# A change to a kernel

A Trainium2 kernel in raw Bass. Each change is traced through the code before it is run; then its result is given, and at the end why.

## The inputs

From the reference program:

~~~python
D_MODEL = 1024
BATCH = 1
SEQ = 512
DEPTH = 1
GRID_W = 64
CTX_LEN = 256
MIX_WIDTH = D_MODEL // 2
HEAD_DIM = 64
GQA_HEADS = MIX_WIDTH // HEAD_DIM
GQA_KV_HEADS = GQA_HEADS // 4
NA_HEADS = MIX_WIDTH // HEAD_DIM
NA_WIN_ROWS = 8
NA_WIN_COLS = 16
FOURIER_WIDTH = MIX_WIDTH
FOURIER_GROUPS = 4
FOURIER_GROUP_DIM = FOURIER_WIDTH // FOURIER_GROUPS
CONV_WIDTH = MIX_WIDTH
CONV_KERNEL = 31
N_BRANCHES = 4
N_EXPERTS = 16
N_EXPERT_GROUPS = 4
EXPERTS_PER_GROUP = N_EXPERTS // N_EXPERT_GROUPS
TOP_K = 2
EXPERT_FF = D_MODEL // 2
Q_BLOCK = 128
ROPE_THETA = 10000.0
EPS = 1e-6
ATTN_SCALE = HEAD_DIM ** -0.5
GQA_Q_WIDTH = GQA_HEADS * HEAD_DIM
GQA_KV_WIDTH = GQA_KV_HEADS * HEAD_DIM
NA_WIDTH = NA_HEADS * HEAD_DIM
PROJ_SIZES = (GQA_Q_WIDTH, GQA_KV_WIDTH, GQA_KV_WIDTH, NA_WIDTH, NA_WIDTH, NA_WIDTH,
              FOURIER_WIDTH, 2 * CONV_WIDTH, N_BRANCHES * D_MODEL)
PROJ_SPLITS = tuple(int(v) for v in np.cumsum(PROJ_SIZES)[:-1])
DEPTH_2 = 2
RET_HEADS = 4
def setup_inputs(seed=0):
    out = dict(first_inputs(seed))
    for name, value in second_inputs(seed + 1).items():
        if name != "x":
            out[name + "_2"] = value
    return out
def setup_inputs(seed=0):
    import zlib
    import numpy as np
    out = dict(_drawn_inputs(seed))
    spreads = {}
    factors = {'norm1_g': 3.274,
     'q_norm_g': 8.0,
     'k_norm_g': 8.0,
     'na_rpb': 8.0,
     'conv_b': 3.572,
     'conv_norm_g': 5.69,
     'attn_norm_w_2': 2.677,
     'ret_norm_w_2': 6.888,
     'dsa_kv_norm_w_2': 8.0,
     'final_norm_w_2': 2.669}
    for name, (base, spread) in spreads.items():
        noise = np.random.default_rng([zlib.crc32(name.encode()), seed]).standard_normal(out[name].shape)
        drawn = base * np.exp(spread * noise) if base else spread * noise
        out[name] = jnp.asarray(drawn.astype(out[name].dtype))
    for name, factor in factors.items():
        out[name] = (out[name] * factor).astype(out[name].dtype)
    return out
~~~

## The kernel

This version passes the check below. Parts that the changes do not touch are left out, as marked.

~~~python
from contextlib import ExitStack
import concourse.bass as bass
from concourse import mybir
import numpy as np
F32 = mybir.dt.float32
F32R = mybir.dt.float32r
I32 = mybir.dt.int32
ALU = mybir.AluOpType
ACT = mybir.ActivationFunctionType
AX = mybir.AxisListType
P = 128
D = 1024
S = 512
C = 256
HD = 64
NK = D // P
NT = S // P
NC = C // P
UN = 512
UK = UN // P
SCALE = HD ** -0.5
# ... lines 22 to 28 left out
NHEADS = 16
KEYS = S + C
NSEL = 128
TAKEN = -3.0e38
BIG_E = 1.0e30
WIN = 127
# ... lines 35 to 46 left out
    def at(self, name, k=1):
        v = self.n.get(name, 0) + k
        for i, adds in self.frames:
            if adds.get(name, 0):
                v = i * adds[name] + v
        return v
    def next(self, name, k=1):
        v = self.at(name, k)
        self.skip(name, k)
        return v
    def skip(self, name, k=1):
        self.n[name] = self.n.get(name, 0) + k
    def loop(self, count, body):
        key = (self.key, self.loops)
        self.loops += 1
        before = dict(self.n)
        with self.eng.Fori(0, count) as i:
            self.frames.append((i, self.turns.get(key, {})))
            body(i)
            self.frames.pop()
        got = {s: v - before.get(s, 0) for s, v in self.n.items() if v != before.get(s, 0)}
        self.turns[key] = got
        for s, v in got.items():
            self.n[s] += (count - 1) * v
# ... lines 71 to 90 left out
def program(nc, t, out, turns, only_first=False):
    ctx = ExitStack()
    with ctx:
        def sb(name, shape, dt=F32):
            return ctx.enter_context(nc.sbuf_tensor(name, shape, dt))
        def flat(ap):
            return ap.rearrange("p a b -> p (a b)")
        sems = Sems(nc, ctx)
        X = sb("X", [P, NT, D])
        BIG = sb("BIG", [P, NT * D])
        hH, hL = sb("hH", [P, NK, S], F32R), sb("hL", [P, NK, S], F32R)
        aH, aL = sb("aH", [P, UK, S], F32R), sb("aL", [P, UK, S], F32R)
        W = [sb(f"W{i}", [P, UK, UN]) for i in range(2)]
# ... lines 104 to 106 left out
        G = sb("G", [P, NK, S])
        Z = sb("Z", [P, 4, S + 2 * PADT])
        F = sb("F", [P, 2, 512])
        AT = sb("AT", [P, 3 * KEYS])
        QS = [sb(f"QS{i}", [P, S]) for i in range(2)]
        KS = [sb(f"KS{i}", [P, KEYS]) for i in range(2)]
        VS = [sb(f"VS{i}", [P, KEYS // P, HD]) for i in range(2)]
        ES = [sb(f"ES{i}", [P, 14, 64]) for i in range(2)]
# ... lines 115 to 120 left out
        IDN = sb("IDN", [P, P])
# ... lines 122 to 128 left out
        MX, MXC, NM, DEN, RD = (sb(n, [P, 2]) for n in ("MX", "MXC", "NM", "DEN", "RD"))
# ... lines 130 to 133 left out
        BKP = ctx.enter_context(nc.psum_tensor("BKP", [P, 2048], F32))
        BK = [BKP[:, i * 512:(i + 1) * 512] for i in range(4)]
        SC = ctx.enter_context(nc.psum_tensor("SCP", [P, 1024], F32))
        TP = ctx.enter_context(nc.psum_tensor("TPP", [P, 1024], F32))
        OB = [BK[0][:, 0:HD], BK[1][:, 0:HD]]
        OT = [BK[0][s * HD:(s + 1) * HD, :] for s in range(2)]
        SCS = [SC[:, :], BKP[:, 1024:2048]]
        qT_d = nc.dram_tensor("qT_scratch", (NHEADS, HD, S), F32).ap()
        kT_d = nc.dram_tensor("kT_scratch", (NHEADS, HD, KEYS), F32).ap()
        v_d = nc.dram_tensor("v_scratch", (NHEADS, KEYS, HD), F32).ap()
        yT_d = nc.dram_tensor("yT_scratch", (512, S), F32).ap()
        gate_d = nc.dram_tensor("gate_scratch", (4 * NK, P, S), F32).ap()
        rpb_d = nc.dram_tensor("rpb_scratch", (8 * 15, 64, WIN), F32).ap()
        xg_d = nc.dram_tensor("xg_scratch", (NTILE * SLOTS, D), F32).ap()
        y_d = nc.dram_tensor("y_scratch", (NTILE * SLOTS, D), F32).ap()
        XN = BIG[:].rearrange("p (t d) -> p t d", t=NT)
# ... lines 150 to 155 left out
        T1, T2 = G[:, 0:4, :], G[:, 4:8, :]
        U1, U2 = BV[:, 0:4, :], BV[:, 4:8, :]
        STB = [ST[0][:], ST[1][:], XN[:, :, 256:768]]
        RPR = G[:, 4:8, :]
        OBR = [TP[:, 0:HD], TP[:, 512:512 + HD]]
# ... lines 161 to 167 stand in the diff
        MW = [W[0][:], W[1][:], G[:, 4:8, :], AT[:, 0:UK * UN].rearrange("p (k n) -> p k n", k=UK)]
        GB, GF = AT[:, 0:D], AT[:, D:2 * D]
        DG = AT[:, 2048:2304]
        VR = F[0:V_ALL, 0, 0:P]
        CWR = F[0:NTAP, 1, :]
# ... lines 173 to 187 left out
        XB = flat(ES[0][:])[:, 0:S]
# ... lines 189 to 197 left out
        SEL, QI = G[:, 0:4, :], G[:, 4:8, :]
# ... lines 199 to 228 left out
        BANKS = [f"bank_free{j}" for j in range(4)]
        @block.sync
        def _(sp):
# ... lines 232 to 236 left out
                sp.wait_ge(sems["w_lo"], T.next("w_lo"))
                if paused:
                    sp.sem_inc(sems["paused"], 1)
# ... lines 240 to 243 left out
            def load(dst, src, name):
                sp.dma_start(dst, src).then_inc(sems[name], 16)
            def row(ap, n):
                return ap.rearrange("(o n) -> o n", o=1).to_broadcast([P, n])
            def pick(ap, l):
                return ap[bass.ds(l, 1)].rearrange("a k n -> (a k) n")
# ... lines 250 to 300 left out
                sp.sem_inc(sems["paused"], 1)
                gate_unit(u, col)
            def heads(count, base, nk, bias=None, before=None, gates=None):
                def qk(h, s):
                    for r in range(2):
                        load(QS[s][r * HD:(r + 1) * HD, :], pick(qT_d, h), f"qk_landed{s}")
                        load(KS[s][r * HD:(r + 1) * HD, 0:nk], pick(kT_d, h)[:, 0:nk], f"qk_landed{s}")
                def values(h, s):
                    load(VS[s][:, 0:nk // P, :], pick(v_d, h)[0:nk, :].rearrange("(t p) d -> p t d", p=P), f"head_landed{s}")
# ... lines 310 to 318 left out
                def later(i):
                    if gates is not None:
                        next_gates(0, i * 512 + (gates + 512))
                    for s in range(2):
                        sp.wait_ge(sems["head_lo"], T.next("head_lo"))
                        sp.sem_inc(sems["paused"], 1)
# ... lines 325 to 327 left out
                    for s in range(2):
                        if bias is None:
                            T.skip("head_nm", NT)
                        else:
                            sp.wait_ge(sems["head_nm"], T.next("head_nm", NT))
                            sp.sem_inc(sems["paused"], 1)
                            bias(i * 2 + (2 + s), s)
                        sp.wait_ge(sems["head_oe"], T.next("head_oe"))
                        sp.sem_inc(sems["paused"], 1)
# ... lines 337 to 343 left out
                sp.wait_ge(sems["head_oe"], T.next("head_oe", 2))
                sp.sem_inc(sems["paused"], 1)
            def retention_head(h, s):
                if h < 2:
                    for b in range(2):
                        sp.wait_ge(sems[f"st_written{b}"], T.at(f"st_written{b}", stored(STORES_2, b, "rv" if b else "rqk")))
                        sp.sem_inc(sems["paused"], 1)
                else:
                    sp.wait_ge(sems["ret_oe"], T.next("ret_oe", NT))
                sp.sem_inc(sems["paused"], 1)
                load(QS[s][0:HD, :], pick(qT_d, h), f"head_landed{s}")
                load(KS[s][0:HD, 0:S], pick(kT_d, h)[:, 0:S], f"head_landed{s}")
                load(VS[s][:, 0:NT, :], pick(v_d, h)[0:S, :].rearrange("(t p) d -> p t d", p=P), f"head_landed{s}")
                load(flat(ES[s][:])[:, 0:S], pick(t["k_decay"], h), f"head_landed{s}")
            def after_retention(s):
                if s == 0:
                    for b in range(3):
                        sp.wait_ge(sems[f"st_written{b}"], T.next(f"st_written{b}", stored(STORES_2, b)))
                        sp.sem_inc(sems["paused"], 1)
                sp.wait_ge(sems["ret_oe"], T.next("ret_oe", NT))
# ... lines 364 to 369 stand in the diff
                gate_unit(u, 3840 + 256 * u)
            heads(8, 0, KEYS, gates=3840)
            sp.wait_ge(sems["rpb_stored"], T.at("rpb_stored", 16 * 8))
            def na_bias(h, s):
                if isinstance(h, int) and h == 0:
                    sp.wait_ge(sems["xg_zeroed"], T.next("xg_zeroed", 16 * NTILE))
                for rr in range(2):
                    src = bass.AP(rpb_d.tensor, h * (15 * 64 * WIN) + ((1 - rr) * 64 * WIN + 63),
                                  [[WIN - 1, 64], [64 * WIN, 14], [1, 64]])
                    load(ES[s][rr * 64:(rr + 1) * 64, :, :], src, f"bias_landed{s}")
# ... lines 380 to 407 left out
            def experts_weights():
                first = T.at("w_lo", 1)
# ... lines 410 to 418 left out
                for m, (n, p) in enumerate(UNITS):
                    own = n if p < 4 else n - 1
                    sp.wait_ge(sems["w_lo"], first + m - (0 if m < 2 else 2))
# ... lines 422 to 426 left out
                    if p < 4:
                        src = pick(t["w_expert_gu"][0], e)[p * 256:(p + 1) * 256, :]
                    else:
                        src = pick(t["w_expert_down"][0], e)[(p - 4) * 256:(p - 3) * 256, :]
# ... lines 431 to 444 left out
            def layer(l):
# ... lines 446 to 448 left out
                sp.sem_inc(sems["paused"], 1)
# ... lines 450 to 453 left out
                load(KNW, t["dsa_kv_norm_w_2"][bass.ds(l, 1), :].to_broadcast([P, P]), "lay_landed")
                load(RNW[:], t["ret_norm_w_2"].rearrange("l h d -> l (h d)")[bass.ds(l, 1), :].to_broadcast([P, 256]), "lay_landed")
                blk(w2, 1920, 72)
                blk(w2, 1024, 384)
                blk(w2, 0, paused=True)
                blk(w2, UN)
                blk(w2, 1992 + UN)
                blk(w2, 1992)
                retention_head(1, 1)
                retention_head(0, 0)
# ... lines 464 to 470 stand in the diff
                def chunk(c):
                    blk(pick(t["w_up_2"], l), c * UN)
                    for hf in range(2):
                        unit(t["w_down_2"][bass.ds(l, 1), bass.ds(c * UN, UN), hf * UN:(hf + 1) * UN]
# ... lines 475 to 480 stand in the diff
            for i in range(NT):
                sp.wait_ge(sems["out_ready"], T.next("out_ready"))
                sp.dma_start(out[0, i * P:(i + 1) * P, :], XN[:, i, :]).then_inc(sems["out_written"], 16)
            sp.wait_ge(sems["out_written"], T.next("out_written", 16 * NT))
        @block.gpsimd
        def _(pool):
# ... lines 487 to 490 left out
            for n in range(NTILE):
                pool.dma_start(xg_d[n * SLOTS:(n + 1) * SLOTS, :].rearrange("p (h d) -> p h d", h=2),
                               flat(ES[0][:])[:, 0:512].unsqueeze(1).to_broadcast([P, 2, 512])).then_inc(sems["xg_zeroed"], 16)
            def store(seq, name, dmas):
# ... lines 495 to 497 left out
                pool.sem_inc(sems["paused"], 1)
                for dst, src in dmas:
                    pool.dma_start(dst, src).then_inc(sems[f"st_written{s}"], 16)
            def qk(dst, s, b0=0, nb=4):
                return [(dst[2 * b:2 * b + 2].rearrange("h d s -> (h d) s"), STB[s][:, b0 + b, 0:dst.shape[2]])
                        for b in range(nb)]
# ... lines 504 to 559 left out
        def _(pe):
# ... lines 561 to 566 left out
                pe.wait_ge(sems["w_lo"], T.next("w_lo"))
# ... lines 568 to 688 left out
            def attend(count, loads, keys, PTB, read, beside=None):
                chunks = lambda n: range(0, keys(n % NT), 512)
                def scores(n):
                    s, tt = (n // NT) % 2, n % NT
                    if tt == 0:
                        pe.wait_ge(sems["head_lo"], T.next("head_lo"))
                    nk = keys(tt)
                    for c0 in range(0, nk, 512):
                        c1 = min(nk, c0 + 512)
                        dst = SCS[n % 2][:, c0:c1]
                        pe.matmul(dst, QX[s][:, tt * P:(tt + 1) * P], KX[s][:, c0:c1], start=True, stop=False,
                                  skip_group_check=True)
                        mm = pe.matmul(dst, QX[s][:, tt * P:(tt + 1) * P], KL[s][:, c0:c1], start=False, stop=True,
                                       skip_group_check=True)
                    mm.then_inc(sems["head_s"], 1)
                def turned(n):
                    pe.wait_ge(sems["head_pn"], T.next("head_pn"))
                    for c, c0 in enumerate(chunks(n)):
                        pe.wait_ge(sems["head_ptc"], T.next("head_ptc:free"))
                        bank = (n if len(chunks(n)) == 1 else c) % 2 * 512
                        for k0 in range(c0, min(c0 + 512, keys(n % NT)), P):
                            mm = pe.transpose(TP[:, bank + k0 - c0:bank + k0 - c0 + P], PR[n % 2][:, k0:k0 + P], IDN[:])
                        mm.then_inc(sems["head_pt"], 1)
                def values(s):
                    done = sum(len(chunks(tt)) for tt in range(NT))
                    pe.wait_ge(sems["head_ptc"], T.next("head_ptc:full", done))
                    pe.wait_ge(sems["head_oe"], T.next("head_oe"))
                    pe.wait_ge(sems[f"head_landed{s}"], T.next(f"head_landed{s}", 16 * loads))
                    nk = keys(NT - 1) // P
                    for kt in range(nk):
                        q0 = kt * P if keys(0) == P else 0
                        mm = pe.matmul(OT[s][:, q0:S], VS[s][:, kt, :], PTB[s][kt // 4][:, kt % 4, q0:S], start=kt == 0,
                                       stop=kt == nk - 1, skip_group_check=True)
                    mm.then_inc(sems["head_o"], 1)
                def body(first, last):
                    for n in range(2 * NT):
                        if n + 2 < 2 * NT or not last:
                            pe.wait_ge(sems[read], T.next(read))
                            scores(n + 2)
                        else:
                            T.skip(read)
                        if beside:
                            beside(n)
                        turned(n)
                        if n % NT == 0 and not (first and n == 0):
                            values(1 if n == 0 else 0)
                for b in BANKS:
                    pe.wait_ge(sems[b], T.at(b))
                pe.sem_inc(sems["head_o"], 2)
                T.skip("head_ptc:full", 2)
                scores(0)
                scores(1)
                body(True, False)
                pe.sem_inc(sems["paused"], 1)
                if count > 4:
                    T.loop(count // 2 - 2, lambda i: body(False, False))
                body(False, True)
                values(1)
                T.skip("head_ptc:free", 2)
                pe.wait_ge(sems["head_oe"], T.next("head_oe", 2))
# ... lines 749 to 754 stand in the diff
                unit((YH[i], YL[i]), 0, "F", UN, True, True)
                if i == 0:
                    pe.wait_ge(sems["cv_step"], 1)
                    for j in range(4):
                        mm = pe.matmul(SC[:, 0:512], ONE, CT[:, j, :], start=j == 0, stop=j == 3)
# ... lines 760 to 770 left out
            def rows_of(src, bank):
                for k in range(NK):
                    mm = pe.matmul(bank[:, k * P:(k + 1) * P], src[:, k * P:(k + 1) * P], IDN[:], start=True, stop=True,
                                   skip_group_check=True)
# ... lines 775 to 798 left out
            pe.matmul(TP[:, 64:128], M_ONE, RT(5).rearrange("p t e -> p (t e)"), start=True, stop=True,
                      skip_group_check=True).then_inc(sems["rt_pe"], 1)
            s0 = slot[0]
            def experts():
                first = T.at("w_lo", 1)
# ... lines 804 to 816 left out
                def unit_of(m, n, p):
                    pe.wait_ge(sems["w_lo"], first + m)
# ... lines 819 to 821 left out
                    k0 = 2 * p if up else 2 * (p - 4)
                    last = UK - 1 if not up else NK - 1
                    for kk in range(2):
                        for hf in range(2):
                            dst = BK[2 * (n % 2) + hf] if up else SC[:, hf * 512:(hf + 1) * 512]
                            c = slice(hf * 512, (hf + 1) * 512)
                            pe.matmul(dst, ah[:, k0 + kk, :], wh[:, kk, c], start=k0 + kk == 0, stop=False,
                                      skip_group_check=True)
                            pe.matmul(dst, ah[:, k0 + kk, :], wl[:, kk, c], start=False, stop=False, skip_group_check=True)
                            mm = pe.matmul(dst, al[:, k0 + kk, :], wh[:, kk, c], start=False, stop=k0 + kk == last,
                                           skip_group_check=True)
# ... lines 833 to 857 left out
            def layer(l):
                pe.wait_ge(sems["norm_xn"], T.next("norm_xn", NT))
                turn_direct(cols_of(XN), NK)
                at = iter([(n, 1 + n // 8, n % 8) for n in range(24)])
# ... lines 862 to 870 left out
                def indexed(u):
                    def go(j):
                        index()
                        if j == 3 and IXTURNS[u] == 5:
                            index()
# ... lines 876 to 893 left out
                def retention(u):
                    def go(j):
                        hd, part = (u * 4 + j) // 5, (u * 4 + j) % 5
                        s = hd % 2
                        if part == 0:
                            pe.wait_ge(sems[f"head_landed{s}"], T.next(f"head_landed{s}", 64))
                        if part < 2:
                            for kt in (2 * part, 2 * part + 1):
                                if part == 1:
                                    pe.wait_ge(sems["ret_d"], T.next("ret_d"))
                                pe.matmul(SC[:, (kt % 2) * 512:(kt % 2) * 512 + S - kt * P], KS[s][0:HD, kt * P:(kt + 1) * P],
                                          QS[s][0:HD, kt * P:S], start=True, stop=True,
                                          skip_group_check=True).then_inc(sems["ret_s"], 1)
# ... lines 907 to 934 left out
                unit(h, 4, "F", UN, False, True, each=retention(0))
                unit(h, 0, "F", UN, True, False, each=retention(1))
                unit(h, 4, "F", UN, False, True, each=retention(2))
                unit(h, 0, "T", UN, True, False, each=retention(3))
# ... lines 939 to 945 stand in the diff
                blk(h, "T")
                blk(h, "T")
                pe.wait_ge(sems["norm_xn"], T.next("norm_xn", NT))
                turn_direct(cols_of(XN), NK)
# ... lines 950 to 954 left out
                pe.sem_inc(sems["paused"], 1)
# ... lines 956 to 959 left out
        def _(act):
# ... lines 961 to 963 left out
            def hi():
# ... lines 965 to 968 left out
                act.activation(WH[s][:], W[s][:], ACT.Copy).then_inc(sems["w_hi"], 1)
# ... lines 970 to 982 left out
            def out(j, nj=4):
                act.wait_ge(sems["gemm_done"], T.at("gemm_done:out", (j + 1) * (4 // nj)))
            def copies(dst, cols=UN, nj=4, ready=None, each=None):
                def go():
                    for j in range(nj):
                        out(j, nj)
                        if each:
                            each(j)
                        act.activation(dst(j), BK[j][:, 0:cols], ACT.Copy).then_inc(sems[BANKS[j]], 1)
                    for j in range(nj, 4):
                        act.sem_inc(sems[BANKS[j]], 1)
                    if ready:
                        act.wait_ge(sems[BANKS[nj - 1]], T.at(BANKS[nj - 1]))
                        act.sem_inc(sems[ready], 1)
# ... lines 997 to 1015 left out
            def split_direct(nk, dst, scale=None):
                for k in range(nk):
                    act.wait_ge(sems["norm_tr"], T.next("norm_tr"))
                    src = TP[:, (k % 2) * 512:(k % 2) * 512 + S]
# ... lines 1020 to 1096 left out
            def gates(n, first, more):
                if more or n < 4:
                    gate_hi(1 - n // 4, n % 4)
                if n % 2:
# ... lines 1101 to 1104 left out
                    act.activation(F[:, b, :], BK[1], ACT.Sigmoid).then_inc(sems["gt_ev"], 1)
            def attend(count, keys, biased, PTB, beside=None, final=False):
                def rounded(s):
                    act.wait_ge(sems[f"qk_landed{s}"], T.next(f"qk_landed{s}", 64))
                    act.activation(QX[s], QS[s][:], ACT.Copy)
                    act.activation(KX[s][:, 0:keys(NT - 1)], KS[s][:, 0:keys(NT - 1)], ACT.Copy).then_inc(sems["head_hi"], 1)
                def exponential(n):
                    nk = keys(n % NT)
                    act.wait_ge(sems["head_nm"], T.next("head_nm"))
                    src = SB[n % 2] if biased else SCS[n % 2]
                    act.activation(PR[n % 2][:, 0:nk], src[:, 0:nk], ACT.Exp, bias=NM[:, n % 2:n % 2 + 1],
                                   scale=SCALE,
                                   accum_out=DEN[:, n % 2:n % 2 + 1]).then_inc(sems["head_exp"], 1)
                def body(last, first=False):
                    for n in range(2 * NT):
# ... lines 1120 to 1126 left out
                        if tt == 0:
                            act.wait_ge(sems["head_o"], T.next("head_o:free"))
                        for c, c0 in enumerate(range(0, keys(tt), 512)):
                            c1 = min(c0 + 512, keys(tt))
                            bank = (n if keys(tt) <= 512 else c) % 2 * 512
                            act.wait_ge(sems["head_pt"], T.next("head_pt"))
                            act.activation(PTB[s][c][:, 0:(c1 - c0) // P, tt * P:(tt + 1) * P],
                                           TP[:, bank:bank + c1 - c0].rearrange("p (k q) -> p k q", q=P),
                                           ACT.Copy).then_inc(sems["head_ptc"], 1)
                act.wait_ge(sems["head_go"], T.next("head_go"))
                act.sem_inc(sems["head_ptc"], 2)
                rounded(0)
                exponential(0)
                act.sem_inc(sems["paused"], 1)
                if beside and not final:
                    body(False, True)
# ... lines 1143 to 1148 stand in the diff
            attend(8, lambda tt: KEYS, False, PTB_1, gates)
            attend(8, lambda tt: KEYS, True, PTB_1, gates, True)
            hi()
            def skip_banks():
                for b in BANKS:
                    T.skip(b)
            def y_hi(i):
# ... lines 1156 to 1160 left out
                act.activation(YH[i], YS[i], ACT.Copy).then_inc(sems["yb_hi"], 1)
# ... lines 1162 to 1176 left out
            def spread(name):
                act.wait_ge(sems[name + "_pe"], T.next(name + "_pe"))
                act.activation(GB, SC[:], ACT.Copy).then_inc(sems[name + "_gb"], 1)
            spread("g1")
            for k in range(NK):
                act.wait_ge(sems["m_go"], T.next("m_go")) if k == 0 else None
                act.activation(hH[:, k, :], BV[:, k, :], ACT.Copy).then_inc(sems["norm_hi"], 1)
            blk()
            act.wait_ge(sems["bc_pe"], T.next("bc_pe"))
            act.activation(A2B, SC[:], ACT.Copy).then_inc(sems["bc_gb"], 1)
            act.wait_ge(sems["bc_pe"], T.next("bc_pe"))
            act.activation(B2B, TP[:], ACT.Copy).then_inc(sems["bc_gb"], 1)
# ... lines 1189 to 1199 left out
            def experts():
                done = T.at("gemm_done:out", 0)
                T.skip("gemm_done:out", 4 * NUNIT)
                free = T.at("gemm_done:w", 0)
                T.skip("gemm_done:w", 4 * (NUNIT - 1))
                def hi_of(m):
                    at = [s0, 1 - s0, 2, 3][m % 4]
# ... lines 1207 to 1246 left out
            def layer(l):
# ... lines 1248 to 1251 left out
                at = iter([(n, 1 + n // 8) for n in range(24)])
# ... lines 1253 to 1260 left out
                def indexed(u):
                    def go(j):
                        relu()
                        if j == 3 and IXTURNS[u] == 5:
                            relu()
                    return go
                def index_kw():
                    for j in range(4):
# ... lines 1269 to 1271 left out
                        act.activation(WIX[:, j, :], BK[j][:, 64:72], ACT.Copy,
                                       scale=8 ** -0.5 * 64 ** -0.5).then_inc(sems[BANKS[j]], 1)
# ... lines 1274 to 1290 left out
                def relus(u):
                    def go():
                        for j in range(4):
                            indexed(u)(j)
                    return go
                def latent_out(s, dst, src):
                    act.wait_ge(sems["uk_pe"], T.next("uk_pe"))
                    act.activation(dst, src, ACT.Copy).then_inc(sems["uk_cp"], 1)
# ... lines 1299 to 1313 left out
                latent_out(1, ST[1][:, :, 0:256], TP[:].rearrange("p (t c) -> p t c", t=NT))
# ... lines 1315 to 1318 left out
                act.sem_inc(sems["st_filled0"], 1)
                act.wait_ge(sems["ix_dve"], T.next("ix_dve", 2))
                gemm(copies(lambda j: STB[2][:, j, :], UN, 4, "st_filled2"))
                begin2("dq")
                gemm(copies(lambda j: ST[0][:, j, :], UN, 4, "st_filled0"))
# ... lines 1324 to 1330 stand in the diff
                blk()
                blk()
                squares("norm", lambda i: X[:, i, :], NT, "x5")
                act.wait_ge(sems["norm_rd"], T.next("norm_rd"))
                split_direct(NK, hH[:], lambda k: AF[:, 3, k:k + 1])
                def chunk(c, more=True):
                    def relu():
                        for j in range(5):
                            if j < 4:
                                out(j)
                                act.activation(G[:, j, :], BK[j], ACT.Relu).then_inc(sems["e_sig"], 1)
                            if j:
                                act.wait_ge(sems[BANKS[j - 1]], T.at(BANKS[j - 1]))
                                act.activation(aH[:, j - 1, :], F[:, (j - 1) % 2, :], ACT.Copy).then_inc(sems["hid_hi"], 1)
# ... lines 1345 to 1349 left out
                act.sem_inc(sems["paused"], 1)
# ... lines 1351 to 1364 left out
        def _(v):
# ... lines 1366 to 1370 left out
            def link(ins):
                ins.then_inc(sems[link_sem], 1)
                v.wait_ge(sems[link_sem], T.next(link_sem))
# ... lines 1374 to 1377 left out
                v.tensor_tensor(WL[s][:], W[s][:], WH[s][:].bitcast(F32), ALU.subtract).then_inc(sems["w_lo"], 1)
# ... lines 1379 to 1462 left out
            v.sem_inc(sems["w_lo"], 2)
# ... lines 1464 to 1522 left out
            def attend(count, keys, bias, put_out, load_incs, other=None, beside=None):
                def remainders(s):
                    nk = keys(NT - 1)
                    v.wait_ge(sems["head_hi"], T.next("head_hi"))
                    v.tensor_tensor(QX[s][HD:P, :], QS[s][HD:P, :], QX[s][HD:P, :].bitcast(F32), ALU.subtract)
                    v.tensor_tensor(KL[s][:, 0:nk], KS[s][:, 0:nk], KX[s][:, 0:nk].bitcast(F32),
                                    ALU.subtract).then_inc(sems["head_lo"], 1)
                def top(n, bias):
                    nk = keys(n % NT)
                    if n % NT == 0 and load_incs:
                        v.wait_ge(sems[f"bias_landed{n // NT}"], T.next(f"bias_landed{n // NT}", load_incs))
                    v.wait_ge(sems["head_s"], T.next("head_s"))
                    c = n % 2
                    if bias is None:
                        link(v.tensor_reduce(MX[:, c:c + 1], SCS[c][:, 0:nk], AX.X, ALU.max))
                    else:
                        v.sem_inc(sems["paused"], 1)
                        bias(n // NT, n % NT, SCS[c], SB[c], MX[:, c:c + 1])
                    v.tensor_scalar(NM[:, c:c + 1], MX[:, c:c + 1], -SCALE, None, ALU.mult).then_inc(
                        sems["head_nm"], 1)
                def normalise(n):
                    c, nk = n % 2, keys(n % NT)
                    v.wait_ge(sems["head_exp"], T.next("head_exp"))
# ... lines 1546 to 1548 left out
                def put(i, s):
                    v.wait_ge(sems["head_o"], T.next("head_o"))
                    put_out(i, s)
                def body(i, first, last, bias, bias_next):
# ... lines 1553 to 1566 left out
                v.wait_ge(sems["w_lo"], T.at("w_lo", 0))
                v.sem_inc(sems["head_go"], 1)
                v.sem_inc(sems["head_oe"], 2)
# ... lines 1570 to 1574 left out
                else:
                    body(0, True, False, bias, bias)
                    body(1, False, False, bias, other)
                    bias = other
                done = 1 if other is None else 2
                v.sem_inc(sems["paused"], 1)
# ... lines 1581 to 1584 left out
                v.wait_ge(sems["head_oe"], T.at("head_oe", 0))
            def to_stage(b):
                def go(i, s):
                    v.tensor_copy(ST[b][s * HD:(s + 1) * HD, bass.ds(i, 1), :].rearrange("p a q -> p (a q)"),
                                  OT[s]).then_inc(sems["head_oe"], 1)
                return go
            v.wait_ge(sems["fo_b"], T.next("fo_b", 4))
            v.wait_ge(sems["st_written1"], T.at("st_written1", stored(STORES_1, 1, "nv")))
            def gate_lo(u, q):
                c = slice(q * 512, (q + 1) * 512)
                v.wait_ge(sems["gt_hi"], T.next("gt_hi"))
                v.tensor_tensor(GWL[u][:, c], GWS[u][:, c], GWH[u][:, c].bitcast(F32), ALU.subtract).then_inc(sems["gt_lo"], 1)
            def conv_taps(j0):
                def go(i, n):
                    if n < 4 or j0 == 0 or not (isinstance(i, int) and i == 3):
                        gate_lo(1 - n // 4, n % 4)
                    if isinstance(i, int) and i * 2 * NT + n == NTAP:
                        return
                    at = n if isinstance(i, int) and i == 0 else i * (2 * NT) + n
                    for j in (j0, j0 + 1):
                        x, w = Z[:, j, bass.ds(at, S)], CW[:, j, bass.ds(at, 1)]
                        if isinstance(i, int) and i == 0 and n == 0:
                            ins = v.tensor_scalar(CU[:, j, :], x, w, None, ALU.mult)
                        else:
                            ins = v.scalar_tensor_tensor(CU[:, j, :], x, w, CU[:, j, :], ALU.mult, ALU.add)
                    link(ins)
                return go
# ... lines 1612 to 1617 stand in the diff
            def na_bias(s, tt, sc, sb, most):
                if tt == 0:
                    link(v.scalar_tensor_tensor(ES[s][:], ES[s][:], 1 / SCALE,
                                                MSK[:].unsqueeze(1).to_broadcast([P, 14, 64]), ALU.mult, ALU.add))
                    v.sem_inc(sems["paused"], 1)
                j0 = 2 * (NT - 1 - tt)
                add_max(sb[:, 0:S], sc[:, 0:S], flat(ES[s][:, j0:j0 + 8, :]), MXC[:, 0:1])
                link(add_max(sb[:, S:KEYS], sc[:, S:KEYS], RNW[:], MXC[:, 1:2]))
                link(v.tensor_tensor(most, MXC[:, 0:1], MXC[:, 1:2], ALU.max))
            v.wait_ge(sems["st_written0"], T.at("st_written0", stored(STORES_1, 0, "fourier")))
# ... lines 1628 to 1631 left out
            def y_lo(i):
                v.wait_ge(sems["yb_hi"], T.next("yb_hi"))
                v.tensor_tensor(YL[i], YS[i], YH[i].bitcast(F32), ALU.subtract).then_inc(sems["yb_used"], 1)
# ... lines 1635 to 1654 left out
            def gated(i, hb):
                def go():
                    v.wait_ge(sems[f"gt_back{hb}"], 16 * (i + 1))
                    for j in range(4):
                        dst = BV[:, hb * 4 + j, :] if i == 0 else F[:, j % 2, :]
                        out(j)
                        v.tensor_tensor(dst, BK[j], GTS[hb][:, j, :], ALU.mult).then_inc(sems[BANKS[j]], 1)
                        if i:
                            v.wait_ge(sems[BANKS[j]], T.at(BANKS[j]))
                            link(v.tensor_tensor(BV[:, hb * 4 + j, :], BV[:, hb * 4 + j, :], F[:, j % 2, :], ALU.add))
                    v.wait_ge(sems[BANKS[3]], T.at(BANKS[3]))
                    v.sem_inc(sems["gt_used"], 1)
# ... lines 1667 to 1813 left out
                def go():
                    for j in range(4):
                        out(j)
                        if j >= 2:
                            v.wait_ge(sems["hid_lo"], T.next("hid_lo"))
                        make(F[:, j % 2, :], j).then_inc(sems[BANKS[j]], 1)
                        if j:
                            rest(j - 1)
                    rest(3)
                    v.wait_ge(sems["hid_lo"], T.next("hid_lo", 2))
# ... lines 1824 to 1829 left out
                        sems["w_lo"], 1)
# ... lines 1831 to 1876 left out
            def layer(l):
# ... lines 1878 to 1901 left out
                        v.sem_inc(sems["paused"], 1)
                        link(v.max(TOP[:], IX[tt]))
                        v.sem_inc(sems["paused"], 1)
# ... lines 1905 to 1928 left out
                def retained(q):
                    hd, part = q // 5, q % 5
# ... lines 1931 to 1941 left out
                def retention_norm(q):
# ... lines 1943 to 1992 left out
                            selected(2)
                    if u % 2:
                        skip_banks()
                selected(3)
# ... lines 1997 to 2017 stand in the diff
                split_direct(2, hH[:], hL[:])
                blk(add_x(0, False))
                blk(add_x(1, False, "x5"))
                link(v.tensor_copy(AF[:, 3, :], VT[:, bass.ds(l * 8 + V_MLP, 8)]))
                normed("norm", lambda i: X[:, i, :], XN, NT)
                split_direct(NK, hH[:], hL[:], lambda k: AF[:, 3, k:k + 1])
                def chunk(c, more=True):
                    def relu_squared(dst, j):
                        v.wait_ge(sems["e_sig"], T.next("e_sig"))
                        return v.tensor_tensor(dst, BK[j], G[:, j, :], ALU.mult)
# ... lines 2028 to 2031 left out
                v.sem_inc(sems["paused"], 1)
# ... lines 2033 to 2097 left out
~~~

## The check

Each version is built for the chip and then run in the instruction-level simulator with its race detector on. The run must end, and the outputs must be finite and agree with the reference within bounds. A version can fail by a data race, a semaphore race, a deadlock, NaN or inf, wrong values, a read of memory that it has not written, or a refusal by the build. The simulator fills memory that was never written with NaN and refuses most reads of bytes that still belong to an earlier tile.

## Change 1, to the kernel above

~~~diff
--- before.py
+++ after.py
@@ -161,7 +161,10 @@
         PR = [AT[:, b * KEYS:(b + 1) * KEYS] for b in range(2)]
         SB = [AT[:, 2 * KEYS:3 * KEYS], flat(W[1][:, 2:4, :])[:, 0:KEYS]]
         PTB_1 = [(W[0][:], W[1][:, 0:2, :]), (BV[:, 0:4, :], BV[:, 4:6, :])]
-        PTB_2 = [(W[0][:],), (XN[:, :, 256:768],)]
+        PT2 = [W[0][:], XN[:, :, 256:768]]
+        SC2, OT2, RD2 = [SC[:, 0:512], BK[2]], BK[0], BK[1]
+        RDW = F[:, 1, :].rearrange("p (s t c) -> p s t c", s=2, t=NT)
+        YF = F[:, 0, :]
         QX = [flat(WH[s][:])[:, 0:S] for s in range(2)]
         KX = [flat(WH[s][:])[:, S:S + KEYS] for s in range(2)]
         KL = [flat(WH[s][:])[:, S + KEYS:S + 2 * KEYS] for s in range(2)]
@@ -364,6 +367,31 @@
                 sp.sem_inc(sems["paused"], 1)
                 if s == 0:
                     load(XB, t["k_dilbias"], "xb_landed")
+            def mixed_heads():
+                def qk(h, s):
+                    for r in range(2):
+                        load(QS[s][r * HD:(r + 1) * HD, :], pick(qT_d, h), f"qk_landed{s}")
+                        load(KS[s][r * HD:(r + 1) * HD, 0:S], pick(kT_d, h)[:, 0:S], f"qk_landed{s}")
+                def values(h, s):
+                    load(VS[s][:, 0:NT, :], pick(v_d, h)[0:S, :].rearrange("(t p) d -> p t d", p=P), f"head_landed{s}")
+                for s in range(2):
+                    after_retention(s)
+                    qk(4 + s, s)
+                for s in range(2):
+                    values(4 + s, s)
+                T.skip("head_o", 2)
+                def later(i):
+                    for s in range(2):
+                        sp.wait_ge(sems["head_lo"], T.next("head_lo"))
+                        sp.sem_inc(sems["paused"], 1)
+                        qk(i * 2 + (6 + s), s)
+                    for s in range(2):
+                        sp.wait_ge(sems["head_o"], T.next("head_o"))
+                        sp.sem_inc(sems["paused"], 1)
+                        values(i * 2 + (6 + s), s)
+                T.loop(5, later)
+                T.skip("head_lo", 2)
+                T.skip("head_o", 2)
             for s in range(2):
                 sp.wait_ge(sems[f"st_written{s}"], T.at(f"st_written{s}", stored(STORES_1, s, "nv" if s else "kv")))
             for u in range(2):
@@ -464,7 +492,7 @@
                 blk(w2, 1992 + 2 * UN)
                 retention_head(2, 0)
                 retention_head(3, 1)
-                heads(12, 4, S, before=after_retention)
+                mixed_heads()
                 wo = pick(t["w_out_2"], l)
                 blk(wo, 0)
                 blk(wo, UN)
@@ -475,6 +503,7 @@
                              .rearrange("a k n -> (a k) n"))
                 sp.sem_inc(sems["paused"], 1)
                 T.loop(FF // UN, chunk)
+            T.skip("head_o", 2 * 10)
             if not only_first:
                 T.loop(2, layer)
                 load(GF, row(t["final_norm_w_2"], D), "gf_landed")
@@ -749,6 +778,60 @@
             attend(8, 1, lambda tt: KEYS, PTB_1, "head_exp", gates)
             T.skip("head_nm", 8 * NT)
             attend(8, 1, lambda tt: KEYS, PTB_1, "head_nm", gates)
+            T.skip("head_exp", 8 * NT)
+            def mixed_attention():
+                def scores(n):
+                    s, tt = (n // NT) % 2, n % NT
+                    if tt == 0:
+                        pe.wait_ge(sems["head_lo"], T.next("head_lo"))
+                    dst, qx = SC2[n % 2][:, 0:(tt + 1) * P], QX[s][:, tt * P:(tt + 1) * P]
+                    pe.matmul(dst, qx, KX[s][:, 0:(tt + 1) * P], start=True, stop=False, skip_group_check=True)
+                    pe.matmul(dst, qx, KL[s][:, 0:(tt + 1) * P], start=False, stop=True,
+                              skip_group_check=True).then_inc(sems["head_s"], 1)
+                def turned(n):
+                    pe.wait_ge(sems["head_exp"], T.next("head_exp"))
+                    pe.wait_ge(sems["head_ptc"], T.next("head_ptc:free"))
+                    for kt in range(n % NT + 1):
+                        c0 = n % 2 * 512 + kt * P
+                        mm = pe.transpose(TP[:, c0:c0 + P], PR[n % 2][:, kt * P:(kt + 1) * P], IDN[:])
+                    mm.then_inc(sems["head_pt"], 1)
+                def values(s):
+                    pe.wait_ge(sems["head_ptc"], T.next("head_ptc:full", NT))
+                    if s == 0:
+                        pe.wait_ge(sems["head_oe"], T.next("head_oe"))
+                    pe.wait_ge(sems[f"head_landed{s}"], T.next(f"head_landed{s}", 16))
+                    rows = slice(s * HD, (s + 1) * HD)
+                    for kt in range(NT):
+                        pe.matmul(OT2[rows, kt * P:S], VS[s][:, kt, :], PT2[s][:, kt, kt * P:S], start=kt == 0,
+                                  stop=kt == NT - 1, skip_group_check=True)
+                    pe.wait_ge(sems["head_rd"], T.next("head_rd", NT))
+                    for tt in range(NT):
+                        mm = pe.matmul(RD2[rows, tt * P:(tt + 1) * P], RDW[:, s, tt, :], IDN[:], start=True, stop=True,
+                                       skip_group_check=True)
+                    mm.then_inc(sems["head_o"], 1)
+                def body(first, last):
+                    for n in range(2 * NT):
+                        if n + 2 < 2 * NT or not last:
+                            pe.wait_ge(sems["head_nm"], T.next("head_nm"))
+                            scores(n + 2)
+                        else:
+                            T.skip("head_nm")
+                        turned(n)
+                        if n % NT == 0 and not (first and n == 0):
+                            values(1 if n == 0 else 0)
+                for b in BANKS:
+                    pe.wait_ge(sems[b], T.at(b))
+                pe.sem_inc(sems["head_o"], 2)
+                T.skip("head_ptc:full", 2)
+                scores(0)
+                scores(1)
+                body(True, False)
+                pe.sem_inc(sems["paused"], 1)
+                T.loop(4, lambda i: body(False, False))
+                body(False, True)
+                values(1)
+                T.skip("head_ptc:free", 2)
+                pe.wait_ge(sems["head_oe"], T.next("head_oe"))
             for i in range(4):
                 pe.wait_ge(sems["yb_used"], i + 1)
                 unit((YH[i], YL[i]), 0, "F", UN, True, True)
@@ -939,7 +1022,7 @@
                 unit(h, 4, "T", UN, False, True, each=retention(4))
                 pe.wait_ge(sems["ret_oe"], T.next("ret_oe", 2))
                 pe.wait_ge(sems["sel_done"], T.next("sel_done"))
-                attend(12, 1, lambda tt: (tt + 1) * P, PTB_2, "head_nm")
+                mixed_attention()
                 pe.wait_ge(sems["mix_ready"], T.next("mix_ready"))
                 turn_direct(cols_of(XN), 2)
                 pe.wait_ge(sems["norm_lo"], T.next("norm_lo", 2))
@@ -1143,6 +1226,45 @@
                 T.loop(count // 2 - (2 if beside and not final else 1), lambda i: body(False))
                 body(True)
                 T.skip("head_o:free", 2)
+            def mixed_attention():
+                def rounded(s):
+                    act.wait_ge(sems[f"qk_landed{s}"], T.next(f"qk_landed{s}", 64))
+                    act.activation(QX[s], QS[s][:], ACT.Copy)
+                    act.activation(KX[s][:, 0:S], KS[s][:, 0:S], ACT.Copy).then_inc(sems["head_hi"], 1)
+                def exponential(n):
+                    nk = (n % NT + 1) * P
+                    act.wait_ge(sems["head_nm"], T.next("head_nm"))
+                    act.activation(PR[n % 2][:, 0:nk], SB[n % 2][:, 0:nk], ACT.Exp, bias=NM[:, n % 2:n % 2 + 1], scale=-1.0,
+                                   accum_out=DEN[:, n % 2:n % 2 + 1]).then_inc(sems["head_exp"], 1)
+                def output(i):
+                    act.wait_ge(sems["head_y"], T.next("head_y"))
+                    act.activation(hH[:, bass.ds(i + 2, 1), :].rearrange("p a q -> p (a q)"), YF, ACT.Copy).then_inc(
+                        sems["head_yh"], 1)
+                def body(i, first, last):
+                    for n in range(2 * NT):
+                        s, tt = n // NT, n % NT
+                        if n + 1 < 2 * NT or not last:
+                            exponential((n + 1) % (2 * NT))
+                        if tt == 1 and not (last and s == 1):
+                            rounded(1 - s)
+                        if tt == 0:
+                            act.wait_ge(sems["head_o"], T.next("head_o:free"))
+                        act.wait_ge(sems["head_pt"], T.next("head_pt"))
+                        act.activation(PT2[s][:, 0:tt + 1, tt * P:(tt + 1) * P],
+                                       TP[:, n % 2 * 512:n % 2 * 512 + (tt + 1) * P].rearrange("p (k q) -> p k q", q=P),
+                                       ACT.Copy).then_inc(sems["head_ptc"], 1)
+                        if n == 2 and not first:
+                            output(i - 1)
+                act.wait_ge(sems["head_go"], T.next("head_go"))
+                act.sem_inc(sems["head_ptc"], 2)
+                rounded(0)
+                exponential(0)
+                body(0, True, False)
+                act.sem_inc(sems["paused"], 1)
+                T.loop(4, lambda i: body(i + 1, False, False))
+                body(5, False, True)
+                output(5)
+                T.skip("head_o:free", 2)
             act.sem_inc(sems["gt_ev"], 1)
             for q in range(4):
                 gate_hi(0, q)
@@ -1324,7 +1446,7 @@
                 begin2("dv")
                 gemm(copies(lambda j: ST[1][:, j, :], UN, 4, "st_filled1"), None, False)
                 act.wait_ge(sems["sel_done"], T.next("sel_done"))
-                attend(12, lambda tt: (tt + 1) * P, True, PTB_2)
+                mixed_attention()
                 act.wait_ge(sems["mix_ready"], T.next("mix_ready"))
                 hi()
                 split_direct(2, hH[:])
@@ -1612,6 +1734,63 @@
             for q in range(4):
                 gate_lo(0, q)
             attend(8, lambda tt: KEYS, None, to_stage(1), 0, beside=conv_taps(0))
+            def mixed_attention(chosen, dilated, beside):
+                def remainders(s):
+                    v.wait_ge(sems["head_hi"], T.next("head_hi"))
+                    v.tensor_tensor(QX[s][HD:P, :], QS[s][HD:P, :], QX[s][HD:P, :].bitcast(F32), ALU.subtract)
+                    v.tensor_tensor(KL[s][:, 0:S], KS[s][:, 0:S], KX[s][:, 0:S].bitcast(F32),
+                                    ALU.subtract).then_inc(sems["head_lo"], 1)
+                def top(n, bias):
+                    c, tt = n % 2, n % NT
+                    nk = (tt + 1) * P
+                    v.wait_ge(sems["head_s"], T.next("head_s"))
+                    v.tensor_tensor_reduce(SB[c][:, 0:nk], SC2[c][:, 0:nk], bias(tt), -SCALE, -TAKEN, ALU.add, ALU.min,
+                                           NM[:, c:c + 1]).then_inc(sems["head_nm"], 1)
+                def inverse(n):
+                    v.wait_ge(sems["head_exp"], T.next("head_exp"))
+                    v.reciprocal(RDW[:, n // NT, n % NT, :], DEN[:, n % 2:n % 2 + 1].to_broadcast([P, HD])).then_inc(
+                        sems["head_rd"], 1)
+                def put(i):
+                    v.wait_ge(sems["head_o"], T.next("head_o"))
+                    link(v.tensor_copy(YF, OT2))
+                    v.tensor_tensor(YF, YF, RD2, ALU.mult).then_inc(sems["head_oe"], 1)
+                    v.wait_ge(sems["head_oe"], T.at("head_oe", i + 2))
+                    v.sem_inc(sems["head_y"], 1)
+                def put_rest(i):
+                    v.wait_ge(sems["head_yh"], T.next("head_yh"))
+                    part = lambda ap: ap[:, bass.ds(i + 2, 1), :].rearrange("p a q -> p (a q)")
+                    v.tensor_tensor(part(hL), YF, part(hH).bitcast(F32), ALU.subtract)
+                def body(i, first, last, bias, bias_next):
+                    for n in range(2 * NT):
+                        s, tt = n // NT, n % NT
+                        if n + 1 < 2 * NT or not last:
+                            top((n + 1) % (2 * NT), bias if n + 1 < 2 * NT else bias_next)
+                        if n == 0 and not first:
+                            v.wait_ge(sems["head_o"], T.next("head_o"))
+                        inverse(n)
+                        if first:
+                            beside(n)
+                        if tt == 1 and not (last and s == 1):
+                            remainders(1 - s)
+                        if n == 1 and not first:
+                            put(i - 1)
+                        if n == 3 and not first:
+                            put_rest(i - 1)
+                v.wait_ge(sems["w_lo"], T.at("w_lo", 0))
+                v.sem_inc(sems["head_go"], 1)
+                v.sem_inc(sems["head_oe"], 1)
+                T.skip("head_o", 2)
+                remainders(0)
+                top(0, chosen)
+                body(0, True, False, chosen, chosen)
+                body(1, False, False, chosen, dilated)
+                v.sem_inc(sems["paused"], 1)
+                T.loop(3, lambda i: body(i + 2, False, False, dilated, dilated))
+                body(5, False, True, dilated, dilated)
+                v.wait_ge(sems["head_o"], T.next("head_o"))
+                put(5)
+                put_rest(5)
+                T.skip("head_oe", 7)
             def add_max(dst, sc, add, most):
                 return v.tensor_tensor_reduce(dst, sc, add, 1.0, TAKEN, ALU.add, ALU.max, most)
             link(v.memset(RNW[:], 0.0))
@@ -1997,21 +2176,8 @@
                 v.sem_inc(sems["sel_done"], 1)
                 T.skip("ret_oe", 4 * NT)
                 v.wait_ge(sems["ret_oe"], T.at("ret_oe", 0))
-                def biased(src):
-                    def go(s, tt, sc, sb, most):
-                        nk = (tt + 1) * P
-                        link(add_max(sb[:, 0:nk], sc[:, 0:nk], src(tt, nk), most))
-                    return go
-                def to_split(k0):
-                    def go(i, s):
-                        part = lambda ap: ap[s * HD:(s + 1) * HD, bass.ds(i + k0, 1), :].rearrange("p a q -> p (a q)")
-                        link(v.tensor_copy(part(hH), OT[s]))
-                        v.tensor_tensor(part(hL), OT[s], part(hH).bitcast(F32), ALU.subtract).then_inc(sems["head_oe"], 1)
-                    return go
                 v.wait_ge(sems["xb_landed"], T.next("xb_landed", 16))
-                attend(12, lambda tt: (tt + 1) * P, biased(lambda tt, nk: SEL[:, tt, 0:nk]), to_split(2), 0,
-                       biased(lambda tt, nk: XB[:, S - nk:S]),
-                       lambda i, n: retention_norm(n) if isinstance(i, int) and i == 0 else None)
+                mixed_attention(lambda tt: SEL[:, tt, 0:(tt + 1) * P], lambda tt: XB[:, S - (tt + 1) * P:S], retention_norm)
                 v.sem_inc(sems["mix_ready"], 1)
                 lo()
                 v.sem_inc(sems["es_free"], 1)
~~~

### Trace

**Step 1. The hunks in order.**
- Names: `PT2` replaces `PTB_2` over the same bytes (`W[0]`, `XN[:, :, 256:768]`). `SC2` is SC bank 0 and `BK[2]`, `OT2` is `BK[0]`, `RD2` is `BK[1]`. `RDW` is `F[:, 1, :]` (2·4·64 = 512) and `YF` is `F[:, 0, :]`.
- SP: `mixed_heads` loads QS, KS and VS, waiting on `head_lo` and `head_o`. It replaces `heads(12, ...)`. `T.skip("head_o", 2 * 10)` precedes the layers.
- PE: `mixed_attention`, with `head_exp`, `head_nm`, `head_rd`, `head_oe`, and a skip of `head_exp`.
- ACT: `mixed_attention`, unnormalised exponentials, `output` writing hH; `head_y`, `head_yh`.
- DVE: `mixed_attention`, the min-reduce into NM, reciprocals into RDW, `put`, `put_rest`. The `biased` and `to_split` blocks go.

**Step 2. Is the new softmax arithmetic right?** The passing `add_max` passes `1.0, TAKEN, ALU.add, ALU.max`, so the operands are scale, start, op0, op1. With `-SCALE, -TAKEN, ALU.add, ALU.min`, SB = -SCALE·(score + bias) and NM is its minimum, which is -SCALE·max. ACT computes exp(-1·SB + NM) = exp(SCALE·(score + bias) - SCALE·max). This assumes the scale multiplies the sum; the passing 1.0 does not show the order. A mask as large as -3e38 would become 3.75e37, still finite. The DVE instruction has one PSUM input, which the PSUM page permits. The sum agrees with the old softmax.

**Step 3. Does division after the value product line up?** `RDW[:, s, tt, :]` holds 1/DEN per query partition over 64 columns. The matmul with IDN puts its transpose in `RD2[rows, tt*P:...]`, 64 × 128, so each query column holds its reciprocal. `OT2` has rows s·64.. of the same shape. `put` copies OT2 to SBUF under `link`, then multiplies by RD2, again one PSUM input. Rows 0–63 and 64–127 are separate quadrants, so the two heads' `start=True` flags do not clear each other. The RD2 matmuls never accumulate.

**Step 4. Score, PR and PT2 rotation.** `scores(n+2)` waits for `head_nm` count n+1, so top(n) has read `SC2[n % 2]`. top(n+1) rewrites SB of n-1 after inverse(n-1) waited for that exponential. ACT's exponential n+1 rewrites PR of n-1 after ACT took `head_pt` for n-1. For head_ptc, `free` at turned(n) needs n+1 with 2 seeded, so copies through n-2 are done: the right TP bank. `full` is 2 + 4 at the first `values(0)`, all four copies of head 0. Totals per layer: ptc 2 + 48 = 50; PE takes 48 + 2 on each side.

**Step 5. RDW reuse and PSUM drain.** head_o is 2 + 12 = 14. DVE skips 2. In body 1 at n = 0 it waits for 3, meaning head 0's matmuls read RDW's s = 0 half before inverse(0) rewrites it. `put(0)` at n = 1 waits for 4, before inverse(4) touches the other half. head_oe is seeded with 1 and put(i) makes i + 2, matching `T.at("head_oe", i + 2)`. PE's `values(0)` of pair 1 waits for 2, after put(0); the last wait is 7 and DVE skips 7. No overwrite or bank conflict between PE and DVE in OT2 or RD2 follows.

**Step 6. Can the engines block?** Body 1: DVE at n = 0 needs head 0's value product, issued by PE in the previous body at n = 4. put(0) at n = 1 needs `values(1)`, issued by PE at n = 0 after turned(0), whose exponential is issued in the previous body. ACT's output at n = 2 needs head_y from DVE's n = 1; DVE's put_rest at n = 3 needs head_yh. SP in trip 0 waits for head_o 3 and 4, both reached by body 1 at n = 0, and then trip 1 issues head 4's Q and K before ACT needs them at n = 5. No cycle appears.

**Step 7. YF, hH and hL.** put(i) overwrites YF only after put_rest(i-1), which had head_yh from ACT, and after its own wait for head_o, behind PE's wait for head_rd from the inverses that DVE issued after put_rest(i-1). ACT writes hH chunks 2 to 7, DVE the same hL chunks, as `to_split(2)` did. Whether `retention_norm` uses F beside body 0 stands in left-out lines.

**Step 8. The end of `mixed_heads` against the next weight loads.** What held SP back before? `heads` ended with `sp.wait_ge(sems["head_oe"], T.next("head_oe", 2))`, and next came `blk(wo, 0)`. The new function ends:
`T.loop(5, later)`, `T.skip("head_lo", 2)`, `T.skip("head_o", 2)`.
`skip` only adds to `self.n`; no instruction is issued.

SP's head_o counter starts each layer with skip 2. Trip 0 waits for 3 and 4 (heads 0, 1), trip 2 for 7 and 8 (heads 4, 5), trip 4 for 11 and 12 (heads 8, 9). The last two completions, heads 10 and 11, are the skipped ones. So SP issues the VS loads of the last pair in trip 4, leaves the loop with heads 8 and 9 finished, and goes on to `blk(wo, 0)`.

**Step 9. Does `w_lo` hold that load?** The printed wait is `sp.wait_ge(sems["w_lo"], T.next("w_lo"))`, and DVE seeds `v.sem_inc(sems["w_lo"], 2)`. Unit M therefore waits for M + 1 with 2 + (remainders made), i.e. units up to M - 2. Before attention DVE executes `v.wait_ge(sems["w_lo"], T.at("w_lo", 0))`: every earlier unit's remainder exists, so the count is M + 2. The first two `wo` units need M + 1 and M + 2. Both pass with no wait. Lines 232–236 are left out; nothing printed there or at the call adds an attention wait.

**Step 10. Who still uses those bytes?** The two units go to W[0] and W[1]. `PT2[0]` is `W[0][:]` and `SB[1]` is in `W[1][:, 2:4, :]`. head_o = 12 is raised by `values(1)` of pair 4, at PE's n = 0 of the last body. Head 10's tiles 1 to 3 are still to be copied by ACT into W[0]; PE reads W[0] in `values(0)` at n = 4; DVE and ACT use SB[1] for odd n through 7. The weight DMA writes both at the same time with no semaphore between. The DMA page says ordering comes from a wait by the issuing engine, and that wait is gone.

**Step 11. Remaining places.** SP's `2 * 10` skip equals two attends of 2 + 8. PE's head_exp is 32 taken plus 32 skipped before the layers, matching ACT's 64. head_rd is 48 against 12 · 4. VS[s] is reloaded only after its head's head_o. These agree.

**Step 12. Weighing.** The unordered weight load over PT2[0] and SB[1] arises on every schedule the printed waits allow, in layer 0 already, and a race detector meets it before any output is compared. Wrong values or a corrupted weight would be its consequence. The remaining doubt is the left-out body of the weight-load helper and of `retention_norm`. The forecast is a data race.

Verdict before the run: it fails with a data race (chance of passing: 12 in 100).

### Result

The version failed with a data race.

~~~text
RaceCondition: Single-core race (core 0)
WRITE(W0) without proper synchronization with prior op WRITE(W0) which is Activation instruction #968, but this WRITE is only synchronized with Activation instructions through #966. The current op is SDMA packets on HWDGE queue of SP (qSPDynamicHW) engines 0,1,2,3,4,5,6,7,8,9,10,11,12,13,14,15 (#505 on engine 0).
Prior Instruction I-12637 : ACT Activation wait:S[head_pt]>=R[Activation_tmp_12634] out=[dt.float32@W0_set:[[2048, 128], [1, 128]]] in=[dt.float32@TPP_set:[[1024, 128], [1, 128]], 0, 1, 0] func=ActivationFunctionType.Copy  update:S[head_ptc]++1
Current Instruction I-1362 :  SP DMACopy out=[dt.float32@W0_set:[[2048, 128], [512, 4], [1, 512]], R64[SP_bcreg0_lo:SP_bcreg0_hi]] in=[dt.float32@in_w_out_2_dram_set:R[SP_tmp_1360][[1024, 128], [131072, 4], [1, 512]], R64[SP_bcreg0_lo:SP_bcreg0_hi]] queue=qSPDynamicHW mode=Copy oob_is_err=True cce_op=AluOpType.bypass single_packet=False ant_dge_precooked=True  update:S[w_landed0]+=16
~~~

## Trying a fix

Steps 8 to 10 found this. SP's DMA #505 writes `W0` while ACT #968, a `head_ptc` copy through `PT2[0]`, is ordered only through #966. The missing `head_o` wait must cover the last pair, count 14, before `blk(wo, 0)`.

~~~diff
--- before.py
+++ after.py
@@ -392,5 +392,6 @@
                 T.loop(5, later)
                 T.skip("head_lo", 2)
-                T.skip("head_o", 2)
+                sp.wait_ge(sems["head_o"], T.next("head_o", 2))
+                sp.sem_inc(sems["paused"], 1)
             for s in range(2):
                 sp.wait_ge(sems[f"st_written{s}"], T.at(f"st_written{s}", stored(STORES_1, s, "nv" if s else "kv")))
~~~

Count 14 comes from PE's last `values(1)`, after its waits on every `head_ptc` copy and every `head_exp`. W[0] and both users of SB[1] are then finished. SP still advances by 2 + 10 + 2 per layer, and the last VS loads precede the wait, so no cycle appears. The remaining risk is a fault hidden behind this one, mainly `retention_norm` sharing F with RDW in left-out lines. Chance of passing: 77 in 100.

The patched version passed the check.

The run confirms that the wait for `head_o` 14 closes the race, and the check found no second fault behind it; the patched version was not run on a chip. The patch cures the fault. It gives up loading the first two `wo` units beside the last pair. The forecast's doubt about `retention_norm` was a guess at left-out lines. The added `paused` increment was not tested alone.

## Why change 1 failed

The DMA page of the Trainium skill says that DMA engines do not wait on semaphores: any wait is made on the issuing sequencer before it dispatches the DMA. A counter skip issues no wait. Before the change, `heads` ended with `sp.wait_ge(sems["head_oe"], T.next("head_oe", 2))`, which held SP until the last outputs were taken. A chip could be harmed too, since no other wait was found to hold the DMA back (not run).

The trace in hindsight. The forecast of a data race was right, by the right cause. Steps 8 to 10 decided it.

Step 10 falls short in "Head 10's tiles 1 to 3 are still to be copied": that is true of those three, but tile 0's copy is unordered too. `values(1)` runs after `turned(0)` but waits for the copies of head 9, not for ACT's copy of tile 0, so tiles 0 to 3 are open. The reported write is 128 columns wide, the shape of a tile 0 copy.

Step 9 rested on the left-out body of the weight-load helper; the result settles that no wait there stopped the load. Step 7 left `retention_norm` open; the race did not settle it, but the patched version passed, so the check found no fault there.

To carry over. When a loader routine is rewritten, check whether its closing wait became a bare counter skip, and whether the next DMA on that queue writes a buffer that the last iterations still use, perhaps under another name.
